# A change to a kernel

A Trainium2 kernel in raw Bass. Each change is traced through the code before it is run; then its result is given, and at the end why.

## The inputs

From the reference program:

~~~python
D_MODEL = 1024
BATCH = 1
SEQ = 256
DEPTH = 2
CHUNK = 64
HEAD_DIM = 64
N_MIX_HEADS = D_MODEL // HEAD_DIM
MEM_HEADS = 4
SELF_HEADS = N_MIX_HEADS - MEM_HEADS
SWA_KV_HEADS = 3
SWA_GROUP = SELF_HEADS // SWA_KV_HEADS
WINDOW = 128
WINDOW_CHUNKS = WINDOW // CHUNK
ROT_DIM = HEAD_DIM // 4
ROT_HALF = ROT_DIM // 2
ROPE_THETA = 500000.0
FOX_BLOCK = 128
MEM_LEN = 256
D_FF = ((8 * D_MODEL // 3 + 127) // 128) * 128
N_EXPERTS = 8
TOP_K = 2
EXPERT_BLOCK = 128
LN_EPS = 1e-5
NEG = -1e30
ATTN_SCALE = HEAD_DIM ** -0.5
DN_ALPHA = (2.0 * DEPTH) ** 0.25
DN_BETA = (8.0 * DEPTH) ** -0.25
N_SWA_LAYERS = (DEPTH + 1) // 2
N_FOX_LAYERS = DEPTH // 2
SWA_IN = (SELF_HEADS + 2 * SWA_KV_HEADS + MEM_HEADS) * HEAD_DIM
FOX_IN = (3 * SELF_HEADS + MEM_HEADS) * HEAD_DIM + SELF_HEADS
DEPTH_2 = 1
D_RWKV = D_MODEL // 2
RWKV_HEADS = D_RWKV // HEAD_DIM
DECAY_LORA = 64
ICL_LORA = 64
GATE_LORA = 128
RWKV_GN_EPS = 64e-5
D_MOBA = D_MODEL // 2
MOBA_HEADS = D_MOBA // HEAD_DIM
def setup_inputs(seed=0):
    out = dict(first_inputs(seed))
    for name, value in second_inputs(seed + 1).items():
        if name != "x":
            out[name + "_2"] = value
    return out
def setup_inputs(seed=0):
    import zlib
    import numpy as np
    out = dict(_drawn_inputs(seed))
    spreads = {}
    factors = {'attn_sinks': 8.0,
     'rwkv_w2_2': 4.504,
     'rwkv_a0_2': 5.219,
     'rwkv_k_k_2': 17.857,
     'rwkv_k_a_2': 3.344,
     'rwkv_ln_w_2': 4.49,
     'rwkv_ln_b_2': 16.306,
     'ssm_a_re_2': 200.0,
     'ssm_glu_b_2': 8.0,
     'gate_b_2': 5.072,
     'router_group_b_2': 12.861,
     'router_expert_b_2': 8.0,
     'ln2_b_2': 2.735,
     'ssm_a_im_2': 30.312,
     'ssm_b_re_2': 30.304,
     'ssm_b_im_2': 34.968,
     'ssm_c_re_2': 29.28,
     'ssm_c_im_2': 32.32,
     'ssm_log_dt_2': 27.4}
    for name, (base, spread) in spreads.items():
        noise = np.random.default_rng([zlib.crc32(name.encode()), seed]).standard_normal(out[name].shape)
        drawn = base * np.exp(spread * noise) if base else spread * noise
        out[name] = jnp.asarray(drawn.astype(out[name].dtype))
    for name, factor in factors.items():
        out[name] = (out[name] * factor).astype(out[name].dtype)
    return out
~~~

## The kernel

This version passes the check below. Parts that the changes do not touch are left out, as marked.

~~~python
from contextlib import ExitStack
import numpy as np
import concourse.bass as bass
from concourse import mybir
ALU = mybir.AluOpType
ACT = mybir.ActivationFunctionType
AX = mybir.AxisListType
F32 = mybir.dt.float32
I32 = mybir.dt.int32
U32 = mybir.dt.uint32
T = 256
D = 1024
DFF = 2816
NE1 = 8
NE2 = 32
CAPS = (80, 84, 60, 76, 64, 72, 68, 72)
# ... lines 17 to 23 left out
RING = 4
# ... lines 25 to 28 left out
SLOT = 4096
# ... lines 30 to 35 left out
def const_table():
# ... lines 37 to 64 left out
    parts["swa"] = np.concatenate([np.where(ok(q, k1), 0, NEG), np.where(ok(q + 128, k2), 0, NEG)], 1)
    parts["caus"] = np.concatenate([np.where(k1 <= q, 0, NEG), np.where(k2 <= q + 128, 0, NEG)], 1)
    parts["dist"] = np.concatenate([np.where(k1 <= q, k1 - q, NEG), np.where(k2 <= q + 128, k2 - q - 128, NEG)], 1)
# ... lines 68 to 78 left out
    parts["caps"] = np.broadcast_to(np.array(CAPS)[None, :], (128, NE1))
    parts["turns"] = np.broadcast_to(np.array(TURNS)[None, :], (128, NE1))
    cols, at, off = [], 0, {}
# ... lines 82 to 97 left out
class Sig:
# ... lines 99 to 101 left out
    def up(self, name):
        assert self.names[self.n] == name, (self.names[self.n], name)
        self.n += 1
        return self.sem, 1
    def at(self, name):
        return self.sem, self.place[name]
    def looped(self, names):
        n = len(names)
        assert self.names[self.n:self.n + n] == names, (self.names[self.n], names)
        self.n += n
# ... lines 112 to 114 left out
    def up(self, sig=None, name=None):
        if sig is None:
            self.n += 1
            self.last = (self.sem, self.n)
            return self.sem, 1
        self.last = sig.at(name)
        return sig.up(name)
class Chunks:
    def __init__(self, plan, slots, sems, where=None, pause=None, between=None):
        self.plan, self.slots, self.sems, self.taken, self.pause = plan, slots, sems, 0, pause
        self.value = []
        self.where = where or [i % len(slots) for i in range(len(plan))]
        count = {}
        for i, (name, src, n, free) in enumerate(plan):
            s = self.where[i]
            if i == pause:
                count = {k: count[k] + 16 * between[k] for k in count}
            count[s] = count.get(s, 0) + 16 * (src.shape[1] if len(src.shape) == 4 else 1)
            self.value.append((sems[s], count[s]))
    def dst(self, i):
        return self.slots[self.where[i]][:, 0:self.plan[i][2]]
    def before(self, i):
        first = self.pause if self.pause and i >= self.pause else 0
        return max((k for k in range(first, i) if self.where[k] == self.where[i]), default=None)
    def take(self, name):
        i = self.taken
        assert self.plan[i][0] == name, (self.plan[i][0], name)
        self.taken += 1
        return self.dst(i), self.value[i]
class Halves:
    def __init__(self, plan, slots, sems, base):
        self.plan, self.slots, self.sems, self.base, self.taken = plan, slots, sems, base, 0
    def parts(self, i):
        slot, src = self.slots[i % len(self.slots)], self.plan[i][1]
# ... lines 149 to 156 left out
    def take(self, name):
        i = self.taken
        assert self.plan[i][0] == name, (self.plan[i][0], name)
# ... lines 160 to 210 left out
def build(nc, dr, out, dbg=None):
    ctx = ExitStack()
    with ctx:
# ... lines 214 to 220 left out
        ringbuf = sb("ringbuf", RING * SLOT + 3072)
# ... lines 222 to 232 left out
        PB = [ctx.enter_context(nc.psum_tensor(f"pb{i}", [128, 512], F32)) for i in range(8)]
# ... lines 234 to 238 left out
        y3 = Y[:, :].rearrange("p (t n) -> p t n", t=2)
        xT = XT[:, :].rearrange("p (j t) -> p j t", j=8)
        def ar(at, *shape):
            n = int(np.prod(shape))
            assert at + n <= 24080, (at, n)
            a = AR[:, at:at + n]
            if len(shape) == 2:
                return a.rearrange("p (a b) -> p a b", a=shape[0])
            if len(shape) == 3:
                return a.rearrange("p (a b c) -> p a b c", a=shape[0], b=shape[1])
# ... lines 249 to 255 stand in the diff
        Vn = ar(3584, 2, 768)
        kmT, vmn = ar(5120, 2, T), ar(5632, 2, T)
        mixT, memT = ar(6144, 8, T), ar(8192, 8, T)
        WB = 10240
        rC, rS = ar(12800, T), ar(13056, T)
        rt1, rt2 = ar(13312, T), ar(13568, T)
        cumT, A2, B2 = ar(13824, T), ar(14080, 6, T), ar(17152, 6, T)
        hT = ar(10240, 22, T)
        RW = ar(0, 8, 36)
        nsink = SM[:, 34:46]
        f12, e12 = rt1[0:12, :], rt2[0:12, :]
        cum12, g12 = cumT[0:12, :], rC[0:12, :]
        G1, L1 = ar(512, 2, 8), ar(544, 2, 8)
        O1, gt1 = ar(576, 2, 2, 8), ar(640, 2, 2)
        pos1, over1, cnt1 = ar(672, 2, 8), ar(688, 2, 8), ar(704, 2, 8)
        flag1, flagf1 = IX[:, 32:33], SM[:, 850:851]
        PS, PG = [ar(1024 + 256 * (e % 2), 2, n) for e, n in enumerate(CAPS)], [ar(1536 + 256 * (e % 2), 2, n) for e, n in enumerate(CAPS)]
# ... lines 273 to 279 stand in the diff
        more, place, used = ar(736, 8, 8), ar(800, 8, 8), ar(864, 2, 8, 8)
        Gp, posp = SM[:, 80:96].rearrange("p (t k) -> p t k", t=2), SM[:, 96:112].rearrange("p (t k) -> p t k", t=2)
        held_of, full_of, whose = SM[:, 112:120], SM[:, 120:128], SM[:, 128:136]
        yaT, ybT, ycT = ar(0, 4, T), ar(1024, 4, T), ar(2048, 4, T)
        GT = ar(3072, EARLY, 3, T)
        zT = ar(6144, 14 * 257).rearrange("p (i t) -> p i t", i=14)
        W0 = 6144 + 14 * 257
        S0 = W0 + 9728
        LW = ar(S0 + 1280, 2, 512)
        E0 = W0 + 5632
# ... lines 290 to 317 left out
        s_ring = [sem(f"s_ring{i}") for i in range(RING)]
        s_ring2 = [sem(f"s_late{i}") for i in range(6)]
        ovG = sig("pass_over", [1, 2])
        oxP, oxA = sig("o2_turned", INST), sig("o2_turned_out", INST)
        DV, A, G = Own(sem("dve_own")), Own(sem("act_own")), Own(sem("pool_own"))
# ... lines 323 to 360 left out
        E8 = range(NE1)
# ... lines 362 to 366 left out
        inP = sig("exp_in", [(1, e, f, x) for e in E8 for f in range(11) for x in range(2)] + [(2, q, f) for q in Q8 for f in range(4)])
        siA = sig("exp_silu", [(1, e, f) for e in E8 for f in range(11)] + [(2, q) for q in Q8])
        hnD = sig("exp_hid", ["free"] + [(1, e, f) for e in E8 for f in range(11)] + [(2, q) for q in Q8])
# ... lines 370 to 372 left out
        dnP = sig("exp_out", [(1, e, f) for e in E8 for f in range(11)] + [(2, q, i) for q in Q8 for i in range(2)])
# ... lines 374 to 413 left out
        plan = []
        def add(name, a, frees):
            for i, f in enumerate(frees):
                plan.append((name, a[i], a.shape[2], f))
        def add_out(name, a, frees):
            for i, f in enumerate(frees):
                n = SLOT if i < 5 else SLOT // 2
                plan.append((name, a[i][:, 0:n], n, f))
        plan.append(("wkv", dr["wkv"][0], SLOT, kvP.at((0, "v"))))
# ... lines 423 to 425 left out
        plan.append(("wkv", dr["wkv"][1], SLOT, kvP.at((1, "v"))))
        add("wo", dr["wo"], [yP.at(("n0", 1, h)) for h in range(2)])
        ends = [len(plan)]
        add("fin", dr["fin"], [ffP.at(("h", 2 * i + 1)) for i in range(11)])
        add_out("fout", dr["fout"], [ffP.at(("c", i)) for i in range(5)] + [yP.at(("n1", 1, 1))])
        ends.append(len(plan))
        add("foqf", dr["foqf"], [fgP.at("f")])
        plan.append(("foT", dr["foT"][0], SLOT, pjP.at((1, 2))))
        add("fov", dr["fov"], [vP.at((1, 0, 1))])
        plan.append(("foT", dr["foT"][1], SLOT, pjP.at((1, 4))))
        plan.append(("foT", dr["foT"][2], SLOT, pjP.at((1, 6))))
        add("fov2", dr["fov2"], [vP.at((1, 1, 1))])
        plan += [("wo", dr["wo"][2 + h], SLOT, yP.at(("n2", 1, h))) for h in range(2)]
        ends.append(len(plan))
        add("u2", dr["u2"], [pjP.at((2, 1))])
        zt = [zP.at(ZO[3]), zP.at(ZO[7]), zP.at(ZO[11]), zP.at(ZO[13])]
        plan += [("z2", dr["z2"][i], SLOT, zt[i]) for i in range(2)]
        add("mqk2", dr["mqk2"], [pjP.at((2, 3)), pjP.at((2, 5))])
        add("mv2", dr["mv2"], [vP.at((2, 0, 1))])
        plan.append(("z2", dr["z2"][2], SLOT, zt[2]))
        add("z2b", dr["z2b"], [zt[3]])
        add("gate2", dr["gate2"], [egP.at((d, 2)) for d in range(EARLY)])
        ends.append(len(plan))
        add("glu", dr["glu"], [glP.at(3)])
        for d in range(8):
            if not all(kept(d, br) for br in range(3)):
                plan.append(("gate2", dr["gate2"][d], 3072, mgP.at((d, 2))))
            if d % 2 == 0:
                plan.append(("up2", dr["up2"][d // 2], 3072, mgP.at((d + 1, 2))))
        add("wo2", dr["wo2"], [yP.at(("n4", 1, h)) for h in range(2)])
        n1 = len(plan)
        plan2 = []
        for q in Q8:
            for i in range(4):
                plan2.append(("e2in", dr["e2in"][q, i], SLOT, inP.at((2, q, i))))
            for i in range(2):
                plan2.append(("e2out", dr["e2out"][q, i], SLOT, dnP.at((2, q, i))))
        slots1 = [ringbuf[:, i * SLOT:(i + 1) * SLOT] for i in range(RING)]
        nw = ends[3] + 2
        nu = [p[0] for p in plan].index("u2")
# ... lines 466 to 478 stand in the diff
        assert at_entry[1:] == [level - 16] * 3
# ... lines 480 to 503 stand in the diff
            class S:
                pass
            s = S()
            s.tag, s.ne, s.nf, s.kin, s.kout, s.G = tag, ne, nf, kin, kout, G_
            s.nc = 8 if by_dim else -(-nf // 4)
            plain = (0, 1, 2, 4, 5, 6) if by_dim else range(s.nc - 1)
            s.halves = [(tt, h) for h in range(2) for tt in range(2)] if by_dim else INST
            s.P = sig(tag + "_p", [(e, x, f) for e in range(ne) for x, m in (("h", range(nf)), ("c", plain)) for f in m])
            s.A = sig(tag + "_silu", [(e, f) for e in range(ne) for f in range(nf)])
            s.H = sig(tag + "_hid", [(e, f) for e in range(ne) for f in range(nf)])
# ... lines 514 to 523 left out
            s.plan = pl
            s.ns = 2
            s.ring = Chunks(pl, [ar(1024 + i * SLOT, SLOT) for i in range(s.ns)], [sem(f"{tag}_w{i}") for i in range(s.ns)])
# ... lines 527 to 529 left out
        def plan_o1(e):
            return ([(dr["ein"][e, i].rearrange("x p n -> p x n"), SLOT) for i in range(11)],
                    [(dr["eout"][e].rearrange("i p (k n) -> p i k n", k=2)[:, :, :, 128 * d:128 * d + 128], DFF) for d in range(8)])
        def plan_o2(e):
            q, j = e // 4, e % 4
            ein = dr["e2in"][q].rearrange("c p (k j n) -> p c k j n", k=2, j=4)[:, :, :, j, :]
            eo = dr["e2out"][q].rearrange("f p (j n) -> p f j n", j=4)[:, :, j, :]
            return [(ein, SLOT)], [(eo, 2048)]
        sec1 = section("o1", plan_o1, NE1, 22, "ein", "eout", over1, True)
# ... lines 539 to 632 left out
        RW2 = ringbuf[:, 2 * SLOT:4 * SLOT]
# ... lines 634 to 639 left out
        R.update(Uv=R["D2t"], SAv=R["P1"], Apn=R["N1"])
        R["ApT"] = F(R["Dl"])
        for n, o in (("PTI", "D2"), ("QW", "Du"), ("ST", "N1t")):
            R[n] = F(R[o]).rearrange("p (i c n) -> p i c n", i=2, c=4)
# ... lines 644 to 656 left out
        def tensor_program(pe):
# ... lines 658 to 668 left out
            def take(name, kt=8, ring=ring):
                w, at = ring.take(name)
# ... lines 671 to 694 left out
            def pieces(l):
                w3 = None
# ... lines 697 to 849 left out
            def ffn_out(kout, ci, f, nf, hT_, w3, nk):
# ... lines 851 to 874 left out
            w3 = take("fin")
            ins = by_tokens([PB[6 + i // 2][:, 256 * (i % 2):256 * (i % 2) + 256] for i in range(4)], [w3] * 4, (0, 256, 128, 384), "n0", "x1")
            ins[1].then_inc(*ffP.up(("h", 0)))
            ins[3].then_inc(*ffP.up(("h", 1)))
            for f in range(2, 22):
                if f % 2 == 0:
                    w3 = take("fin")
# ... lines 882 to 884 left out
                tile_T(PB[b][:, 0:256], w3, 8, (f % 2) * 128, 128, xT)
                tile_T(PB[b][:, 256:512], w3, 8, (2 + f % 2) * 128, 128, xT).then_inc(*ffP.up(("h", f)))
            for ci in range(4):
                w3 = take("fout", 4)
                for j in range(4):
                    f = 4 * ci + j
                    pe.wait_ge(*ffD.at(f))
                    for tt in range(2):
                        for h in range(2):
                            ins = pe.matmul(PB[2 * h + tt][:, :], hT[:, f, tt * 128:(tt + 1) * 128], w3[:, j, h * 512:(h + 1) * 512],
# ... lines 895 to 922 left out
            def gather(m, e, free, PS_, PG_, XG_):
                n = PS_[e].shape[2]
                pe.wait_ge(*seD.at((m, e)))
                for q in range(2):
                    b = 6 + q
                    pe.wait_ge(*free[q])
                    for k in range(4):
                        dt_ = 4 * q + k
                        for tt in range(2):
                            for h_ in HALF if m == 1 else WHOLE:
                                ins = pe.matmul(PB[b][h_, k * n:(k + 1) * n], x3[:, tt, dt_ * 128 + h_.start:dt_ * 128 + h_.stop], PS_[e][:, tt, :],
# ... lines 934 to 949 left out
            def gather1(e, free):
                n = CAPS[e]
                pe.wait_ge(*seD.at((1, e)))
                for q in range(2):
                    pe.wait_ge(*free[q])
                    for k in range(4):
                        dt_ = 4 * q + k
                        for tt in range(2):
                            for h_ in HALF:
                                ins = pe.matmul(PB[6 + q][h_, k * n:(k + 1) * n], x3[:, tt, dt_ * 128 + h_.start:dt_ * 128 + h_.stop], PS[e][:, tt, :],
                                                start=tt == 0, stop=tt == 1)
                    ins.then_inc(*gaP.up((1, e, q)))
            def gates_turn(e, free):
                pe.wait_ge(*free)
                for tt in range(2):
                    ins = pe.transpose(PB[2][0:CAPS[e], tt * 128:(tt + 1) * 128], PG[e][:, tt, :], ident)
                ins.then_inc(*pgP.up((1, e)))
            slot_ranks(1, NE1, cnt1)
# ... lines 968 to 971 left out
            def turn(e, free):
                pe.wait_ge(*ytD.at((e, 10)))
                for h in range(2):
                    pe.wait_ge(*free[h])
                    for k in range(4):
                        ins = pe.transpose(PB[6 + h][0:CAPS[e], k * 128:(k + 1) * 128], YT[e][:, 4 * h + k, :], ident)
# ... lines 978 to 983 left out
                for tt, h in SCAT:
                    if (tt, h) == (1, 1):
                        pe.wait_ge(*acD.at((1, e, 0, 0)))
                    one(SCAT[(tt, h)][:, :], PGT[e][:, tt * 128:(tt + 1) * 128], YS[e][:, h * 512:(h + 1) * 512]).then_inc(*saP.up((1, e, tt, h)))
            def s5_turn(src, free, ready, done):
                pe.wait_ge(*bzD.at(ready))
                for k in range(2):
                    pe.wait_ge(*free[k])
                    for q in range(4):
# ... lines 993 to 1003 stand in the diff
                for x in range(2):
                    pe.wait_ge(*in_there(11 * e + f, x))
# ... lines 1006 to 1017 stand in the diff
                return ytD.at(step_of(s - 1) if s else "scaled")
            def down(e, f):
                pe.wait_ge(*hnD.at((1, e, f)))
# ... lines 1021 to 1027 stand in the diff
                    assert hnD.at((1, e, f0 - 1))[1] == read_before(e, f0 - 1)[1]
# ... lines 1029 to 1050 stand in the diff
                up(e, 0)
                if e:
                    down(e - 1, 10)
                if e == NE1 - 1:
                    s5_turn(Z.rearrange("p k (q n) -> p (k q) n", q=4), [acD.at((1, e - 2, 0, 1)), acD.at((1, e - 2, 1, 0))], "z", btP)
                elif e >= 2:
# ... lines 1057 to 1064 stand in the diff
                    gates_turn(e + 1, acD.at((1, e - 2, 1, 1)) if e >= 2 else pgA.at((1, e)))
# ... lines 1066 to 1079 stand in the diff
            def turned_again():
                for k, (tt, h) in enumerate(INST):
                    for jj in range(4):
                        j = 4 * h + jj
                        ins = pe.transpose(PB[4 + k][:, jj * 128:jj * 128 + 128], x3[:, tt, j * 128:(j + 1) * 128], ident)
                    ins.then_inc(*oxP.up((tt, h)))
                pe.wait_ge(*oxA.at((1, 1)))
            def overflow(s, flag, n, last):
                pe.wait_ge(*flD.at(n))
                with pe.register("flag_pe_" + s.tag) as reg:
                    pe.reg_load(reg, flag)
                    with pe.If_ne(reg, 0):
                        pe.wait_ge(*last)
                        pe.sem_inc(bars[n - 1], 1)
# ... lines 1094 to 1096 left out
                        for e in range(s.ne):
                            for f in range(s.nf):
                                if f % 2 == 0 and s.nc == 8:
                                    w, at = s.ring.take(s.kin)
                                    pe.wait_ge(*at)
                                    gate3, up3 = [w[:, 2048 * x:2048 * x + 2048].rearrange("p (j n) -> p j n", j=8) for x in range(2)]
                                elif f % 2 == 0:
                                    w3 = take(s.kin, 8, s.ring)
                                    gate3, up3 = w3[:, :, 0:256], w3[:, :, 256:512]
# ... lines 1106 to 1112 left out
                            if s.nc == 8:
                                for d in range(8):
                                    w3 = take(s.kout, s.nf, s.ring)
                                    for tt in range(2):
                                        if d % 4 == 0 and e:
                                            pe.wait_ge(*s.acc.at((e - 1, tt, d // 4)))
                                        for f in range(s.nf):
                                            pe.wait_ge(*s.H.at((e, f)))
                                            ins = pe.matmul(PB[2 * (d // 4) + tt][:, (d % 4) * 128:(d % 4) * 128 + 128],
                                                            s.hT[:, f, tt * 128:(tt + 1) * 128], w3[:, f, :], start=f == 0, stop=f == s.nf - 1)
# ... lines 1123 to 1128 left out
                            while f < s.nf:
                                nk = min(4, s.nf - f)
                                w3 = take(s.kout, nk, s.ring)
                                for j, tt in ffn_out(s.kout, ci, f, s.nf, s.hT, w3, nk):
                                    pe.wait_ge(*s.H.at((e, f + j)))
                                    for h in range(2):
                                        if f + j == 0 and e:
                                            pe.wait_ge(*s.acc.at((e - 1, tt, h)))
                                        ins = pe.matmul(PB[2 * h + tt][:, :], s.hT[:, f + j, tt * 128:(tt + 1) * 128],
                                                        w3[:, j, h * 512:(h + 1) * 512], start=f + j == 0, stop=f + j == s.nf - 1)
# ... lines 1139 to 1145 left out
            overflow(sec1, flag1[0:1, :], 1, saP.at((1, NE1 - 1, 1, 1)))
            normed_tile("n3", "x4", 0)
            w3 = take("u2")
            ins = by_tokens([PB[4 + i // 2][:, 256 * (i % 2):256 * (i % 2) + 256] for i in range(4)], [w3] * 4, (0, 128, 256, 384), "n3", "x4")
            ins[1].then_inc(*pjP.up((2, 0)))
            ins[3].then_inc(*pjP.up((2, 1)))
            def projections():
                for p in range(2, 6):
                    if p % 2 == 0:
                        w3 = take("mqk2")
                    b = 4 + p % 2
                    pe.wait_ge(*pjA.at((2, p - 2)))
                    for i in range(2):
                        o = 256 * (p % 2) + 128 * i
                        for j in range(8):
                            ins = pe.matmul(PB[b][:, i * 256:i * 256 + 256], w3[:, j, o:o + 128], xT[:, j, :], start=j == 0, stop=j == 7)
# ... lines 1162 to 1165 left out
                w3 = take("mv2")
                for tt in range(2):
                    pe.wait_ge(*pjA.at((2, 4 + tt)))
                    for j in range(8):
                        ins = pe.matmul(PB[4 + tt][:, :], xT[:, j, tt * 128:(tt + 1) * 128], w3[:, j, :], start=j == 0, stop=j == 7)
# ... lines 1171 to 1193 left out
            def z_steps(first_, last_):
                for k in range(first_, last_):
                    if k % 4 == 0:
                        z_steps.w3 = take("z2" if k < 12 else "z2b")
                    w3 = z_steps.w3
# ... lines 1199 to 1203 left out
                    for j in range(8):
                        o = 128 * (k % 4)
                        ins = pe.matmul(z_bank(k)[:, 0:256], w3[:, j, o:o + 128], xT[:, j, :], start=j == 0, stop=j == 7)
# ... lines 1207 to 1220 left out
            def early_gates():
                for d in range(EARLY):
                    w3 = take("gate2")
                    for br in range(3):
                        pe.wait_ge(*(egA.at((d, br - 1)) if br else egA.at((d - 1, 2)) if d else zR.at(ZO[13])))
                        for j in range(8):
                            ins = pe.matmul(PB[5][:, 0:256], w3[:, j, br * 128:(br + 1) * 128], xT[:, j, :], start=j == 0, stop=j == 7)
# ... lines 1228 to 1285 left out
            def rw_second(j):
# ... lines 1287 to 1298 left out
                def prod(b, l, r, x):
                    for n_ in range(8):
                        for h_ in HALF:
                            ins = one(PB[b][h_, n_ * 64:n_ * 64 + 64], l[h_, n_, :], r[h_, n_, :] if r is not None else c["i64"][h_, :])
# ... lines 1303 to 1358 left out
                for n_, i, p, tt in INST2:
                    for h_ in HALF:
                        ins = one(PB[3][h_, n_ * 64:n_ * 64 + 64], R["LakT"][h_, n_, :], n.Vn[h_, i, tt, 64 * p:64 * p + 64])
# ... lines 1362 to 1365 left out
                for n_, i, p, tt in INST2:
                    for h_ in HALF:
                        ins = one(PB[2][h_, n_ * 64:n_ * 64 + 64], R["MT"][h_, n_, :], n.An[h_, i, tt, 64 * p:64 * p + 64])
# ... lines 1369 to 1449 left out
            w3 = take("glu", 4)
            pe.wait_ge(*ydD.at(3))
            for i in range(4):
                b = 4 + i
                pe.wait_ge(*(r3A.at(1), egA.at((EARLY - 1, 2)), r1D.at((1, "bons")), sqD.at(3))[i])
                tile_T(PB[b][:, 0:256], w3, 4, i * 128, 128, ycT)
                tile_T(PB[b][:, 256:512], w3, 4, (4 + i) * 128, 128, ycT).then_inc(*glP.up(i))
            n = 0
            u5 = None
            for d in range(8):
                if not all(kept(d, br) for br in range(3)):
                    g3 = take("gate2")
                if d % 2 == 0:
                    w, at = ring.take("up2")
# ... lines 1464 to 1490 left out
            for q in Q8:
# ... lines 1492 to 1495 left out
                if q >= 2:
                    pe.wait_ge(*hnD.at((2, q - 2)))
                for ci in range(4):
# ... lines 1499 to 1505 left out
                    ins.then_inc(*inP.up((2, q, ci)))
# ... lines 1507 to 1510 left out
                pe.wait_ge(*hnD.at((2, q)))
# ... lines 1512 to 1519 left out
                for f in range(2):
# ... lines 1521 to 1527 left out
                    ins.then_inc(*dnP.up((2, q, f)))
            scatter(2, NE2 // 4 - 1, PGT2, YS2)
            overflow(sec2, flag2[0:1, :], 2, saP.at((2, NE2 // 4 - 1, 1, 1)))
        def vector_program(v):
# ... lines 1532 to 1535 left out
            def tt_(o, a, b, op):
                return v.tensor_tensor(o, a, b, op)
# ... lines 1538 to 1833 left out
            def ordered():
                ranks, total = PB[3][:, 0:16].rearrange("p (t k) -> p t k", t=2), PB[3][:, 16:24]
                io = c["iota"][:, 0:NE1]
                across = lambda a_: a_.unsqueeze(1).to_broadcast([128, NE1, NE1])
                down_ = lambda a_: a_.unsqueeze(2).to_broadcast([128, NE1, NE1])
                v.scalar_tensor_tensor(key, total, float(NE1), io, ALU.mult, ALU.subtract).then_inc(*DV.up())
# ... lines 1840 to 1846 left out
                tt_(place, across(before), down_(c["turns"]), ALU.is_equal).then_inc(*DV.up())
# ... lines 1848 to 1852 left out
                v.tensor_copy(IX[:, 40:40 + NE1], whose).then_inc(*DV.up(flD, "order"))
# ... lines 1854 to 1863 left out
                tt_(over1, ranks, held_of.unsqueeze(1).to_broadcast([128, 2, NE1]), ALU.is_ge).then_inc(*DV.up())
# ... lines 1865 to 1872 left out
            def select1(e):
# ... lines 1874 to 1876 left out
                for tt in range(2):
                    v.tensor_scalar(PS[e][:, tt, :], c["iota"][:, 0:CAPS[e]], at[:, tt, e:e + 1], None, ALU.is_equal).then_inc(*DV.up())
# ... lines 1879 to 1881 left out
            def summed(s):
                e, f = step_of(s)
                v.wait_ge(*dnP.at((1, e, f)))
# ... lines 1885 to 1887 left out
                for h in range(2):
                    part, got = F(YT[e][:, 4 * h:4 * h + 4, :]), PB[h][:, 0:4 * CAPS[e]]
# ... lines 1890 to 1893 left out
            def rows_of(e):
# ... lines 1895 to 1897 left out
                v.tensor_copy(YS[e][:, 512:1024], PB[7][0:CAPS[e], :]).then_inc(*DV.up(ysD, (1, e)))
            b2 = v_["br1"].unsqueeze(1).to_broadcast([128, 2, 8])
            v.wait_ge(*rtP.at(1))
            tt_(L1, PB[7][:, 0:16].rearrange("p (t k) -> p t k", t=2), b2, ALU.add).then_inc(*DV.up(hnD, "free"))
            v.memset(key, 0.0).then_inc(*DV.up(ytD, "free"))
            top2(1, L1, 8, O1, gt1, 256)
            slots(1, NE1, O1, G1, gt1, pos1, cnt1)
            v.wait_ge(*DV.last)
            select1(0)
            gathered(1, 0, XG, None)
            ordered()
            v.tensor_scalar(Y[:, :], X[:, :], ALPHA1, None, ALU.mult).then_inc(*DV.up(ytD, "scaled"))
            v.wait_ge(*DV.last)
            select1(1)
# ... lines 1912 to 1927 stand in the diff
                    if f == 4 and e == NE1 - 1:
                        scattered(1, e - 1)
                        s5_output()
                    if f == 7 and e == 0:
                        s5_coefficients()
                    if f == 7 and e:
                        next(matrices, None)
                        next(matrices, None)
                if e and e + 1 < NE1:
                    scattered(1, e - 1)
            summed(11 * NE1 - 1)
            rows_of(NE1 - 1)
            scattered(1, NE1 - 1)
# ... lines 1941 to 2060 left out
                v.scalar_tensor_tensor(n.AT, n.AT, -1.0, n.Wm, ALU.mult, ALU.mult).then_inc(*up("at"))
# ... lines 2062 to 2083 left out
            def rw_second(j):
# ... lines 2085 to 2091 left out
                def plus(dst, b, other, x):
                    v.wait_ge(*pe_(x))
                    tt_(F(dst), F(other), PB[b][:, :], ALU.add).then_inc(*up(x))
                def take(dst, b, x):
                    v.wait_ge(*pe_(x))
                    v.tensor_copy(F(dst), PB[b][:, :]).then_inc(*up(x))
# ... lines 2098 to 2282 left out
            for q in Q8:
                hn = HN2[q % 2]
                v.wait_ge(*siA.at((2, q)))
                tt_(hn, hn, PB[4 + q % 2][:, 256:512], ALU.mult).then_inc(*DV.up(hnD, (2, q)))
# ... lines 2287 to 2290 left out
                if q + 1 < NE2 // 4:
                    gathered(2, q + 1, XG2, inP.at((2, q - 1, 3)) if q else None)
                v.wait_ge(*dnP.at((2, q, 1)))
# ... lines 2294 to 2299 left out
        def scalar_program(a):
# ... lines 2301 to 2307 left out
            def proj(l, pair, dsts):
                a.wait_ge(*pjP.at((l, pair)))
                for k, (dst, scale) in enumerate(dsts):
                    ins = copy(dst, PB[4 + pair % 2][:, k * 256:k * 256 + 256], scale)
                ins.then_inc(*A.up(pjA, (l, pair)))
# ... lines 2313 to 2392 left out
            def overflow(s, flag, n):
                a.wait_ge(*flD.at(n))
                with a.register("flag_a_" + s.tag) as reg:
                    a.reg_load(reg, flag)
                    with a.If_ne(reg, 0):
                        a.wait_ge(*A.last)
                        a.sem_inc(bars[n - 1], 1)
# ... lines 2400 to 2406 left out
                        for e in range(s.ne):
                            for f in range(s.nf):
# ... lines 2409 to 2413 left out
                                a.activation(s.hT[:, f, :], PB[4 + f % 4][:, 0:256], ACT.Silu)
# ... lines 2415 to 2429 left out
            for f in range(22):
                a.wait_ge(*ffP.at(("h", f)))
                a.activation(hT[:, f, :], PB[4 + (f + 2) % 4][:, 0:256], ACT.Silu).then_inc(*A.up(ffA, f))
# ... lines 2433 to 2448 left out
            def left_half(m, e, last, YS_):
                a.wait_ge(*dnP.at((m, e, last)))
# ... lines 2451 to 2462 left out
            a.dma_start(c5, dr["s5c"]).then_inc(s_b5, 16)
            warm(33, ACT.Exp).then_inc(*A.up())
            top2(1, 256)
            gates_turned(1, 0, PGT)
            def rows_of(e):
                a.wait_ge(*tuP.at((1, e, 0)))
                if e:
                    a.wait_ge(*saP.at((1, e - 1, 1, 1)))
                copy(YS[e][:, 0:512], PB[6][0:CAPS[e], :]).then_inc(*A.up(ysA, (1, e)))
# ... lines 2472 to 2485 stand in the diff
            rows_of(NE1 - 1)
            overflow(sec1, flag1[0:1, :], 1)
            norm("n3", "x4")
            a.wait_ge(*lnX.at(("n3", 1, 1)))
            a.dma_start(F(LW), dr["lora"]).then_inc(s_lora, 16)
            for p in range(2):
                proj(2, p, [(ycT[:, j, :], None) for j in (2 * p, 2 * p + 1)])
            def projections():
                for p in range(2, 6):
# ... lines 2495 to 2603 left out
            def rw_second(j):
                n = Pairs(j)
                def take(dst, b, x):
                    a.wait_ge(*r2P.at((j, x)))
                    copy(dst if len(dst.shape) == 2 else F(dst), PB[b][:, :]).then_inc(*A.up(r2A, (j, x)))
# ... lines 2609 to 2674 left out
            for q in Q8:
                a.wait_ge(*inP.at((2, q, 3)))
                if q:
                    a.wait_ge(*tuP.at((2, q - 1)))
                a.activation(HN2[q % 2], PB[4 + q % 2][:, 0:256], ACT.Silu).then_inc(*A.up(siA, (2, q)))
# ... lines 2680 to 2682 left out
                if q:
                    a.wait_ge(*dnP.at((2, q - 1, 1)))
# ... lines 2685 to 2690 left out
        def gpsimd_program(g):
# ... lines 2692 to 2697 left out
            for h_ in (0, 64):
                g.memset(A2[h_:h_ + 2, :, :], 1.0)
                ins = g.memset(B2[h_:h_ + 2, :, :], 1.0)
# ... lines 2701 to 2743 left out
            def overflow(s, flag, n, m):
                g.wait_ge(*flD.at(n))
                with g.register("flag_g_" + s.tag) as reg:
                    g.reg_load(reg, flag)
                    with g.If_ne(reg, 0):
                        g.wait_ge(*G.last)
                        g.wait_ge(*acD.at((m, 7, 1, 1)))
                        g.sem_inc(bars[n - 1], 1)
# ... lines 2752 to 2764 left out
                g.sem_inc(*ovG.up(n))
# ... lines 2766 to 2776 left out
        def sync_program(sp):
            at = [0]
            def chunk():
                i = at[0]
                k = ring.before(i)
                if k is not None:
                    sp.wait_ge(*plan[k][3])
                elif i >= nu:
                    sp.wait_ge(*loop_free[where[i]])
                sp.dma_start(ring.dst(i), plan[i][1]).then_inc(ring.value[i][0], 16)
                at[0] += 1
            def chunks_to(i):
                while at[0] < i:
                    chunk()
            def expert_at(e):
                if e == 0:
                    return slice(0, 1)
                sp.wait_ge(*flD.at("order"))
                return bass.ds(sp.value_load(IX[0:1, 40 + e:41 + e], min_val=1, max_val=NE1 - 1), 1)
            def load_in(who, s):
                f = s % 11
                for x in range(2):
# ... lines 2799 to 2811 stand in the diff
                sp.wait_ge(*lnX.at((st, 1, 1)))
            def overflow(s, flag, n):
                sp.wait_ge(*flD.at(n))
                with sp.register("flag_s_" + s.tag) as reg:
                    sp.reg_load(reg, flag)
                    with sp.If_ne(reg, 0):
                        sp.sem_inc(bars[n - 1], 1)
                        sp.wait_ge(bars[n - 1], 4)
                        for i, (_, src, n_, _) in enumerate(s.plan):
                            if i >= s.ns:
                                sp.wait_ge(*s.plan[i - s.ns][3])
                            dst, sem_ = s.ring.dst(i), s.ring.value[i][0]
                            if len(src.shape) == 4:
                                d4 = dst.rearrange("p (a b n) -> p a b n", a=src.shape[1], b=src.shape[2])
                                for k in range(src.shape[1]):
                                    sp.dma_start(d4[:, k], src[:, k]).then_inc(sem_, 16)
                            elif len(src.shape) == 3:
                                sp.dma_start(dst.rearrange("p (a n) -> p a n", a=src.shape[1]), src).then_inc(sem_, 16)
                            else:
                                sp.dma_start(dst, src).then_inc(sem_, 16)
                        sp.wait_ge(*s.acc.at((s.ne - 1, 1, 1)))
# ... lines 2833 to 2839 stand in the diff
            chunks_to(1)
            sp.dma_start(x3, dr["x"].rearrange("a (t p) d -> p (a t) d", p=128)).then_inc(s_x, 16)
            chunks_to(2)
            sp.dma_start(POS[:, :], dr["pos"]).then_inc(s_p, 16)
            sp.dma_start(CST[:, 128:], dr["cst"][:, 128:]).then_inc(s_c, 16)
            sp.dma_start(VC[:, :], dr["vec"]).then_inc(s_v, 16)
            chunks_to(RING)
            gains(0, GB[:, :])
            for k, st in enumerate(("n0", "n1", "n2")):
                chunks_to(min(ends[k] + RING, ends[2]))
                if k == 2:
                    load_in(expert_at(0), 0)
# ... lines 2852 to 2859 stand in the diff
            for e in range(NE1):
# ... lines 2861 to 2869 stand in the diff
            chunks_to(nu + RING)
            overflow(sec1, flag1[0:1, :], 1)
            chunks_to(nw)
            sp.wait_ge(*r3D.at((0, "out")))
            sp.wait_ge(*r2D.at((1, "yy")))
            chunks_to(nw + 2)
            sp.wait_ge(*r3D.at((1, "out")))
            for i in range(4):
                load2(i)
            chunks_to(n1)
            sp.wait_ge(*mgA.at(BESIDE[-1]))
            gains(4, GB[:, :])
            for i in range(RING):
                sp.wait_ge(*plan[n1 - RING + i][3])
# ... lines 2884 to 2924 left out
def layout(I):
    I = {k: np.asarray(a) for k, a in I.items()}
    r = lambda a, b: np.arange(a, b)
    A = {}
# ... lines 2929 to 2948 left out
    A["ein"] = np.stack([np.stack([cols(w, [g[0:256], g[256:512]]) for g in pairs(DFF)]) for w in I["w_exp_in"][0]])
    A["eout"] = np.stack([rowsk(w, 2) for w in I["w_exp_out"][0]])
# ... lines 2951 to 2958 left out
    up = np.stack([I["w_up_rwkv_2"][0], I["w_up_moba_2"][0], I["w_up_ssm_2"][0]])
# ... lines 2960 to 2995 left out
def program(nc, arrays, dbg=()):
    dr = {n: nc.dram_tensor("in_" + n, a.shape, mybir.dt.from_np(a.dtype), kind="ExternalInput").ap() for n, a in arrays.items()}
# ... lines 2998 to 3008 left out
~~~

## The check

Each version is built for the chip and then run in the instruction-level simulator with its race detector on. The run must end, and the outputs must be finite and agree with the reference within bounds. A version can fail by a data race, a semaphore race, a deadlock, NaN or inf, wrong values, a read of memory that it has not written, or a refusal by the build. The simulator fills memory that was never written with NaN and refuses most reads of bytes that still belong to an earlier tile. The race detector takes semaphore waits and drains, with what follows from them, as order. Queue order serves between TensorE's matmuls and transposes, except in the row-tile case below; on another engine it does not order a compute instruction's write after an earlier compute instruction's read, whatever the distance. It also counts as data races, when nothing orders them, two engines on one PSUM bank and 32-partition quadrant, reads included; two matmuls from different row tiles of one tiling mode into one bank and quadrant; and two Pool instructions in which different Q7 cores both read or both write the same 16 partitions, the cores being counted from each operand's start partition. A wait on an engine's compute instruction covers its earlier compute instructions. Most reads of SBUF or PSUM bytes last written under another tensor's name are refused, padding included.

## Change 1, to the kernel above

~~~diff
--- before.py
+++ after.py
@@ -249,7 +249,7 @@
             return a
         F = lambda a: a.rearrange("p a b -> p (a b)")
         SCAT = {(0, 0): PB[2], (0, 1): PB[6], (1, 0): PB[7], (1, 1): PB[2]}
-        UP = (PB[4], PB[5], PB[3])
+        UP = (PB[4], PB[5])
         mem = ar(18900, 2, D)
         qT, kT = ar(0, 6, T), ar(1536, 6, T)
         qcT = ar(3072, 2, T)
@@ -273,7 +273,7 @@
         PGT = [ar(2048 + 256 * (e % 3), 256)[0:n, :] for e, n in enumerate(CAPS)]
         MC = max(CAPS)
         XG = [ar(2816 + 8 * MC * (e % 2), 8, n) for e, n in enumerate(CAPS)]
-        HID = [[ar(2816 + 16 * MC + 2 * MC * k, 2, n) for k in range(3)] for n in CAPS]
+        HID = [[ar(2816 + 16 * MC + 2 * MC * k, 2, n) for k in range(2)] for n in CAPS]
         YT = [ar(2816 + 22 * MC + 8 * MC * (e % 2), 8, n) for e, n in enumerate(CAPS)]
         YS = [ar(2816 + 38 * MC, 1024)[0:n, :] for n in CAPS]
         key, before = SM[:, 64:72], SM[:, 72:80]
@@ -466,13 +466,13 @@
         where = [i % RING for i in range(nu)] + [0, 2, 3] + [(1 + i) % 2 for i in range(nw - nu - 3)]
         where += [(2 + i) % RING for i in range(n1 - nw)]
         NS1 = 11 * NE1
-        fills = [len(range(k, NS1, 3)) for k in range(3)]
-        ring = Chunks(plan, slots1, s_ring, where, ends[2], (fills[2], fills[0] + 1, fills[1] + 1, fills[2] + 1))
+        fills = NS1 // 2
+        ring = Chunks(plan, slots1, s_ring, where, ends[2], (0, fills + 1, fills + 1, fills + 1))
         assert nu == ends[2]
-        IN1 = [[ringbuf[:, 2048 * k:2048 * k + 2048] for k in pair] for pair in ((2, 3), (4, 5), (0, 1))]
-        OUT1 = [ringbuf[:, 2048 * k:2048 * k + 2048] for k in (8, 6, 7)]
-        in_sem = [(s_ring2[0], s_ring[1]), (s_ring2[1], s_ring[2]), (s_ring2[2], s_ring[0])]
-        out_sem = [s_ring2[3], s_ring2[4], s_ring[3]]
+        IN1 = [[ringbuf[:, 2048 * k:2048 * k + 2048] for k in pair] for pair in ((2, 3), (4, 5))]
+        OUT1 = [ringbuf[:, 2048 * k:2048 * k + 2048] for k in (8, 6)]
+        in_sem = [(s_ring2[0], s_ring[1]), (s_ring2[1], s_ring[2])]
+        out_sem = [s_ring2[2], s_ring[3]]
         cleared = [plan[max(i for i in range(nu) if where[i] == k)][3] for k in range(RING)]
         at_entry = [max(v for s_, v in ring.value[0:nu] if s_ is s_ring[k]) for k in range(RING)]
         level = at_entry[0]
@@ -480,24 +480,24 @@
         def step_of(s):
             return s // 11, s % 11
         def in_there(s, x):
-            return in_sem[s % 3][x], level + 16 * (s // 3 + 1)
+            return in_sem[s % 2][x], level + 16 * (s // 2 + 1)
         def out_there(s):
-            return out_sem[s % 3], level + 16 * (s // 3 + 1)
+            return out_sem[s % 2], level + 16 * (s // 2 + 1)
         def in_free(s, x):
-            if s < 3:
-                return cleared[(1, 2, 0)[s]]
-            return inP.at((1, *step_of(s - 3), x))
+            if s < 2:
+                return cleared[(1, 2)[s]]
+            return inP.at((1, *step_of(s - 2), x))
         def out_free(s):
-            if s < 3:
+            if s < 2:
                 return cleared[3] if s else None
-            return dnP.at((1, *step_of(s - 3)))
-        loop_free = [inP.at((1, NE1 - 1, 9, 1)), inP.at((1, NE1 - 1, 10, 1)), inP.at((1, NE1 - 1, 8, 1)), dnP.at((1, NE1 - 1, 9))]
+            return dnP.at((1, *step_of(s - 2)))
+        loop_free = [cleared[0], inP.at((1, NE1 - 1, 9, 1)), inP.at((1, NE1 - 1, 10, 1)), dnP.at((1, NE1 - 1, 10))]
         late = [[ar(24080 - (i + 1) * SLOT, SLOT)] for i in range(3)]
         late.append([ar(24080 - 3 * SLOT - HALF_SLOT, HALF_SLOT), CST[:, CT.shape[1] - HALF_SLOT:CT.shape[1]]])
         late += [[slots1[where[n1 - RING + i]]] for i in range(RING)]
         late += [[ar(24080 - 4 * SLOT - HALF_SLOT, SLOT)], [XT[:, :], GB[:, :]]]
         last = [where[n1 - RING + i] for i in range(RING)]
-        filled = [level + 16 * n for n in fills + fills[0:2]] + [0]
+        filled = [level + 16 * fills] * 3 + [0] * 3
         base = filled[0:4] + [max(n_ for s_, n_ in ring.value if s_ is s_ring[k]) for k in last] + filled[4:]
         ring2 = Halves(plan2, late, s_ring2[0:4] + [s_ring[k] for k in last] + s_ring2[4:], base)
         def section(tag, plan_, ne, nf, kin, kout, G_, by_dim):
@@ -993,11 +993,11 @@
                         ins = pe.transpose(PB[6 + k][:, q * 128:q * 128 + 128], src[:, 4 * k + q, :], ident)
                     ins.then_inc(*done.up(k))
             def up_half(e, f, x):
-                w3, n = IN1[(11 * e + f) % 3][x].rearrange("p (j n) -> p j n", j=8), CAPS[e]
+                w3, n = IN1[(11 * e + f) % 2][x].rearrange("p (j n) -> p j n", j=8), CAPS[e]
                 for t in (2 * x, 2 * x + 1):
                     for k in range(8):
                         for h_ in HALF:
-                            ins = pe.matmul(UP[f % 3][h_, t * n:(t + 1) * n], w3[:, k, (t % 2) * 128 + h_.start:(t % 2) * 128 + h_.stop],
+                            ins = pe.matmul(UP[f % 2][h_, t * n:(t + 1) * n], w3[:, k, (t % 2) * 128 + h_.start:(t % 2) * 128 + h_.stop],
                                             XG[e][:, k, :], start=k == 0, stop=k == 7)
                 return ins
             def up(e, f):
@@ -1006,12 +1006,12 @@
                     up_half(e, f, x).then_inc(*inP.up((1, e, f, x)))
             def down_rows(e, f):
                 s, n = 11 * e + f, CAPS[e]
-                w3 = OUT1[s % 3].rearrange("p (k n) -> p k n", k=2)
+                w3 = OUT1[s % 2].rearrange("p (k n) -> p k n", k=2)
                 for d in range(8):
                     for k in range(2):
                         for h_ in HALF:
                             o = d * 128 + h_.start
-                            ins = pe.matmul(PB[d // 4][h_, (d % 4) * n:(d % 4 + 1) * n], w3[:, k, o:o + 64], HID[e][s % 3][:, k, :], start=k == 0, stop=k == 1)
+                            ins = pe.matmul(PB[d // 4][h_, (d % 4) * n:(d % 4 + 1) * n], w3[:, k, o:o + 64], HID[e][s % 2][:, k, :], start=k == 0, stop=k == 1)
                 return ins
             def read_before(e, f):
                 s = 11 * e + f
@@ -1021,7 +1021,7 @@
                 pe.wait_ge(*out_there(11 * e + f))
                 pe.wait_ge(*read_before(e, f))
                 down_rows(e, f).then_inc(*dnP.up((1, e, f)))
-            def threes(e, f0, turns):
+            def twos(e, f0, turns):
                 s0 = 11 * e + f0
                 with pe.register(f"hid{e}_{f0}") as hid, pe.register(f"in{e}_{f0}") as landed, pe.register(f"out{e}_{f0}") as out_landed:
                     pe.reg_mov(hid, hnD.at((1, e, f0 - 1))[1])
@@ -1029,22 +1029,22 @@
                     pe.reg_mov(landed, in_there(s0, 0)[1])
                     pe.reg_mov(out_landed, out_there(s0 - 1)[1])
                     with pe.Fori(0, turns, 1):
-                        for f in range(f0, f0 + 3):
+                        for f in range(f0, f0 + 2):
                             s = 11 * e + f
                             for x in range(2):
-                                pe.wait_ge(in_sem[s % 3][x], landed)
+                                pe.wait_ge(in_sem[s % 2][x], landed)
                                 up_half(e, f, x).then_inc(inP.sem, 1)
-                            if s % 3 == 2:
+                            if s % 2:
                                 pe.reg_add(landed, landed, 16)
                             pe.wait_ge(hnD.sem, hid)
                             pe.wait_ge(ytD.sem, hid)
-                            pe.wait_ge(out_sem[(s - 1) % 3], out_landed)
+                            pe.wait_ge(out_sem[(s - 1) % 2], out_landed)
                             down_rows(e, f - 1).then_inc(dnP.sem, 1)
-                            if (s - 1) % 3 == 2:
+                            if (s - 1) % 2:
                                 pe.reg_add(out_landed, out_landed, 16)
                             pe.reg_add(hid, hid, 1)
-                inP.looped([(1, e, f, x) for f in range(f0, f0 + 3 * turns) for x in range(2)])
-                dnP.looped([(1, e, f - 1) for f in range(f0, f0 + 3 * turns)])
+                inP.looped([(1, e, f, x) for f in range(f0, f0 + 2 * turns) for x in range(2)])
+                dnP.looped([(1, e, f - 1) for f in range(f0, f0 + 2 * turns)])
             for e in range(NE1):
                 for q in range(2):
                     pe.wait_ge(*xgD.at((1, e, q)))
@@ -1057,8 +1057,6 @@
                     gather1(e + 1, [acD.at((1, e - 2, 0, 1)), acD.at((1, e - 2, 1, 0))])
                 elif e:
                     gather1(e + 1, [xgD.at((1, e, 0)), xgD.at((1, e, 1))])
-                up(e, 1)
-                down(e, 0)
                 if e == 0:
                     gather1(1, [xgD.at((1, 0, 0)), xgD.at((1, 0, 1))])
                 if e + 1 < NE1:
@@ -1066,14 +1064,14 @@
                 if e:
                     turn(e - 1, [xgD.at((1, e + 1, h)) if e + 1 < NE1 else btA.at(h) for h in range(2)])
                 if e + 1 < NE1:
-                    threes(e, 2, 3)
+                    twos(e, 1, 5)
                     if e:
                         scatter1(e - 1, pgA.at((1, e + 1)))
                 else:
-                    threes(e, 2, 1)
+                    twos(e, 1, 2)
                     scatter1(e - 1, acD.at((1, e - 2, 1, 1)))
                     s5_turn(dup, [acD.at((1, e - 1, 0, 1)), acD.at((1, e - 1, 1, 0))], "dup", ctP)
-                    threes(e, 5, 2)
+                    twos(e, 5, 3)
             down(NE1 - 1, 10)
             turn(NE1 - 1, [ctD.at(0), ctD.at(1)])
             scatter1(NE1 - 1, acD.at((1, NE1 - 2, 1, 1)))
@@ -1912,16 +1910,16 @@
             for e in range(NE1):
                 for f in range(11):
                     v.wait_ge(*siA.at((1, e, f)))
-                    hn, n = F(HID[e][(11 * e + f) % 3]), CAPS[e]
-                    tt_(hn, hn, UP[f % 3][:, 2 * n:4 * n], ALU.mult).then_inc(*DV.up(hnD, (1, e, f)))
+                    hn, n = F(HID[e][(11 * e + f) % 2]), CAPS[e]
+                    tt_(hn, hn, UP[f % 2][:, 2 * n:4 * n], ALU.mult).then_inc(*DV.up(hnD, (1, e, f)))
                     if f or e:
                         summed(11 * e + f - 1)
                     if f == 0 and e:
                         if e + 1 < NE1:
                             gathered(1, e + 1, XG, inP.at((1, e - 1, 10, 1)))
-                    if f == 1 and e == 0:
+                    if f == 0 and e == 0:
                         gathered(1, 1, XG, None)
-                    if f == 1 and e:
+                    if f == 0 and e:
                         rows_of(e - 1)
                     if f == 4 and e + 2 < NE1:
                         select1(e + 2)
@@ -2472,14 +2470,14 @@
             for e in range(NE1):
                 for f in range(11):
                     a.wait_ge(*inP.at((1, e, f, 1)))
-                    a.activation(F(HID[e][(11 * e + f) % 3]), UP[f % 3][:, 0:2 * CAPS[e]], ACT.Silu).then_inc(*A.up(siA, (1, e, f)))
+                    a.activation(F(HID[e][(11 * e + f) % 2]), UP[f % 2][:, 0:2 * CAPS[e]], ACT.Silu).then_inc(*A.up(siA, (1, e, f)))
                     if f == 0 and e == NE1 - 1:
                         for k in range(2):
                             a.wait_ge(*btP.at(k))
                             copy(BBt[:, k, :], PB[6 + k][:, :]).then_inc(*A.up(btA, k))
-                    if f == 1 and e + 1 < NE1:
+                    if f == 0 and e + 1 < NE1:
                         gates_turned(1, e + 1, PGT)
-                    if f == 1 and e:
+                    if f == 0 and e:
                         rows_of(e - 1)
                     if f == 7 and e == 0:
                         s5_coefficients()
@@ -2799,13 +2797,13 @@
                     sp.wait_ge(*in_free(s, x))
                     if s < 2 and x:
                         sp.sem_inc(in_sem[s][1], 16)
-                    sp.dma_start(IN1[s % 3][x], dr["ein"][who, f, x].rearrange("o p n -> (o p) n")).then_inc(in_sem[s % 3][x], 16)
+                    sp.dma_start(IN1[s % 2][x], dr["ein"][who, f, x].rearrange("o p n -> (o p) n")).then_inc(in_sem[s % 2][x], 16)
             def load_out(who, s):
                 if out_free(s):
                     sp.wait_ge(*out_free(s))
-                if s == 2:
-                    sp.sem_inc(out_sem[2], 16)
-                sp.dma_start(OUT1[s % 3], dr["eout"][who, s % 11].rearrange("o p n -> (o p) n")).then_inc(out_sem[s % 3], 16)
+                if s == 1:
+                    sp.sem_inc(out_sem[1], 16)
+                sp.dma_start(OUT1[s % 2], dr["eout"][who, s % 11].rearrange("o p n -> (o p) n")).then_inc(out_sem[s % 2], 16)
             def gains(k, dst):
                 sp.dma_start(dst, dr["gb"][k]).then_inc(s_g, 16)
             def normed(st):
@@ -2833,7 +2831,7 @@
             def load2(i):
                 for dst, src in ring2.parts(i):
                     sp.dma_start(dst, src).then_inc(ring2.sem(i), 16)
-            for k in range(5):
+            for k in range(3):
                 sp.sem_inc(s_ring2[k], level)
             sp.dma_start(CST[:, 0:128], dr["cst"][:, 0:128]).then_inc(s_i, 16)
             sp.dma_start(mem, dr["mem"].rearrange("a (t p) d -> p (a t) d", p=128)).then_inc(s_m, 16)
@@ -2852,8 +2850,6 @@
                     load_out(expert_at(0), 0)
                     load_in(expert_at(0), 1)
                     load_out(expert_at(0), 1)
-                    load_out(expert_at(0), 2)
-                    load_in(expert_at(0), 2)
                 normed(st)
                 gains(k + 1, gains_of("n%d" % (k + 1)))
             before_ = expert_at(0)
@@ -2861,9 +2857,9 @@
                 who = expert_at(e)
                 for f in range(11):
                     s = 11 * e + f
+                    if s >= 2:
+                        load_in(who, s)
                     if s >= 3:
-                        load_in(who, s)
-                    if s >= 4:
                         load_out(who if f else before_, s - 1)
                 before_ = who
             load_out(before_, NS1 - 1)
~~~

### Trace

1. The hunks in order:
- `UP` drops `PB[3]`, leaving PB[4] and PB[5].
- `HID` goes from 3 buffers to 2.
- `fills`, `between`, `IN1`, `OUT1`, `in_sem`, `out_sem`, `loop_free`, `filled` and the `*_there`/`*_free` functions go from period 3 to period 2.
- `up_half`, `down_rows` and `threes` become period 2, with `threes` renamed `twos`.
- The PE expert loop loses `up(e, 1)` and `down(e, 0)` and calls `twos(e, 1, 5)`, or 2 + 3 turns for e=7.
- DVE and ACT index `f % 2` and `s % 2`. The f==1 work moves to f==0.
- SP presets three semaphores, prefetches steps 0 and 1, then loads in from s=2 and out from s-1=2.

2. Ring space. `IN1[0]` is columns 4096..8191 (slot 1) and `IN1[1]` is 8192..12287 (slot 2). `OUT1[0]` starts at 16384 and runs to 18431, inside 4*4096+3072=19456. `OUT1[1]` starts at 12288 (slot 3). `in_free` for s=0,1 gives `cleared[1]` and `cleared[2]`, and `out_free(1)` gives `cleared[3]`. The slots match.

3. Semaphore levels. Are the counts consistent? s_ring[1..3] enter at level-16, and `sem_inc(..., 16)` lifts each to level. `in_sem[s][1]` does it for s=0,1 and `out_sem[1]` at s==1. s_ring2[0..2] are preset to level by `range(3)`. There are 88 steps, 44 per buffer. Step 0 waits for level+16 and step 87 for level+16*44. `between` is (0, 45, 45, 45): 44 fills plus the one lift. s_ring[0] is untouched, so 0. `filled` is level+704 three times, then 0. All agree.

4. Registers of `twos(e, 1, 5)`. For e=0, s0=1: `landed`=level+16. s=1 waits for it and adds 16, then s=2 waits for level+32=`in_there(2)`. `out_landed` starts at `out_there(0)`=level+16; s-1=1 waits for level+16 and then adds. For e=1, s0=12: `landed`=level+16*7. s=12 is even, so no add; s=13 waits for level+16*7 and adds; s=14 needs level+16*8. For out, s-1=11 waits for level+96 on buffer 1 and adds, and s-1=12 waits for level+112. Two steps per turn keep the parity. For e=7, turns 2 and 3 cover f=1..4 and 5..10. `looped` receives 20 `inP` names per expert for ten steps. Correct.

5. HID with two buffers. ACT writes `HID[e][s % 2]` after `inP(s)`. The last reader is `down_rows(s-2)`, issued on PE before up(s): the order is up(s-1), down(s-2), up(s), and at a boundary it is up(11), down(10), up(12). A wait on an engine's compute instruction covers its earlier compute instructions, so the old read is finished.

6. Moved work and cycles. For e=0, PE runs up(0,0), gather1(1), gates_turn(1), then `twos`. DVE at f=0 multiplies and then copies the gather, with select1(1) done before its loop. For e=1 to 6, DVE at f=0 runs `summed` of (e-1,10), `gathered`, then `rows_of(e-1)`. PE has issued down(e-1,10), the gather and `turn` before `twos`, and `turn` waits for ytD (e-1,10) and xgD (e+1,h), both produced before `rows_of`. At e=7 ACT does btA before `rows_of`, which is the order `turn` needs. No cycle shows.

7. SP order. `load_in(s)` waits for `inP` of s-2, and `load_out(s-1)` waits for dnP of s-3. PE can reach both with the loads already issued. At the tail, slot 1 waits for f=9 (s=86, even), slot 2 for f=10 (s=87), slot 3 for dnP of s=87, and slot 0 for `cleared[0]`. These are the true last readers.

8. Two PSUM banks inside an expert: does up(f) overwrite unread results of f-2? The iteration of f-1 waits `pe.wait_ge(hnD.sem, hid)` for (e,f-2) before down(f-2). DVE's multiply of f-2 follows `siA` of f-2, so ACT and DVE have both finished with that bank. This closes for f=2..10. For f=1, PB[5] was last used by (e-1,9), whose hnD was awaited before down(e-1,9). Closed.

9. Two PSUM banks across experts. The index is `UP[f % 2]`, not `s % 2`. Step (e-1,10) uses UP[0]=PB[4] and step (e,0) uses UP[0]=PB[4] as well. Under the old period, 10%3=1 gave PB[5] and 0 gave PB[4], so adjacent steps differed. What now stands between up(e-1,10) and up(e,0)? The last loop iteration waits for hnD of (e-1,9), not of (e-1,10). The wait for (e-1,10) is in `down(e - 1, 10)`, which comes after `up(e, 0)`.

10. Could another wait cover it for e>=2? `scatter1(e-2, ...)` ends expert e-1 on PE and waits for `acD.at((1, e-2, 0, 0))` before its last product. DVE calls `scattered(1, e-2)` after its f loop of expert e-1, hence after the multiply of (e-1,10). The body of `scattered` is left out, but if it raises acD, these boundaries are ordered.

11. For e=1 that cover is missing: `twos(0, 1, 5)` is followed by `if e: scatter1`, skipped at e=0. PE next waits only for `xgD.at((1, 1, q))`, which DVE raises in `gathered(1, 1, XG, None)` at f==0 of expert 0, long before (0,10). Then `up(1, 0)` waits only for `in_there(11, x)`. SP issued that DMA after `in_free(11, x)`=inP of (0,9,x), and its earlier waits reach at most dnP of step 7. None implies that silu(0,10) or the multiply of (0,10) has run.

12. The accesses follow. PE's up(0,10) raises inP. ACT reads PB[4] columns 0..159 for Silu, and DVE then reads PB[4] columns 160..319. Meanwhile PE passes down_rows(0,9) and writes up(1,0) into PB[4] from column 0, on partitions 0..127. The Trainium skill's PSUM page says TensorE writing a bank × quadrant while ScalarE or VectorE reads it is a collision and must be semaphore-guarded; nothing guards it here. The data could also be overwritten before the multiply reads the up half.

13. Weighing: loads, counts, HID and the moved work hold. The unordered PB[4] rewrite at the boundary between expert 0 and expert 1 is on the unconditional path and lacks an ordering edge on every schedule. Wrong values are only a timing-dependent consequence. The forecast is that the race detector reports PE's write against the ACT or DVE read of PB[4].

Verdict before the run: it fails with a data race (chance of passing: 4 in 100).

### Result

The version failed with a data race.

~~~text
PsumBankConflict: PSUM bank conflict (core 0): PE WRITE(pb4) and the earlier Activation READ(pb4) both use PSUM bank 4, partitions 0-31, and nothing orders them: the earlier instruction is Activation instruction #212 and engine PE is only synchronized with Activation instructions through #211.
Prior Instruction I-3362 : ACT Activation wait:S[exp_in]>=22 out=[dt.float32@arena_set+4160:[[24080, 128], [1, 160]]] in=[dt.float32@pb4_set:[[512, 128], [1, 160]], 0, 1, 0] func=ActivationFunctionType.Silu  update:S[exp_silu]++1
Current Instruction I-11809 :  PE Matmult wait:S[s_late1]>=240 out=[dt.float32@pb4_set:[[512, 64], [1, 84]]] in=[dt.float32@arena_set+3488:[[24080, 128], [1, 84]], dt.float32@ringbuf_set+8192:[[19456, 128], [1, 64]]] start_tensor_calc=True stop_tensor_calc=False tile_size=(128, 64) tile_position=(0, 0) 
~~~

## Trying a fix

Step 9 found it, with steps 11 and 12: the PE write I-11809 to pb4 is up(1, 0), and Activation instruction #212, I-3362, is the Silu of (0, 10), covered only through #211. Indexing UP by the running step separates neighbours.

~~~diff
--- before.py
+++ after.py
@@ -998,5 +998,5 @@
                     for k in range(8):
                         for h_ in HALF:
-                            ins = pe.matmul(UP[f % 2][h_, t * n:(t + 1) * n], w3[:, k, (t % 2) * 128 + h_.start:(t % 2) * 128 + h_.stop],
+                            ins = pe.matmul(UP[(11 * e + f) % 2][h_, t * n:(t + 1) * n], w3[:, k, (t % 2) * 128 + h_.start:(t % 2) * 128 + h_.stop],
                                             XG[e][:, k, :], start=k == 0, stop=k == 7)
                 return ins
@@ -1912,5 +1912,5 @@
                     v.wait_ge(*siA.at((1, e, f)))
                     hn, n = F(HID[e][(11 * e + f) % 2]), CAPS[e]
-                    tt_(hn, hn, UP[f % 2][:, 2 * n:4 * n], ALU.mult).then_inc(*DV.up(hnD, (1, e, f)))
+                    tt_(hn, hn, UP[(11 * e + f) % 2][:, 2 * n:4 * n], ALU.mult).then_inc(*DV.up(hnD, (1, e, f)))
                     if f or e:
                         summed(11 * e + f - 1)
@@ -2471,5 +2471,5 @@
                 for f in range(11):
                     a.wait_ge(*inP.at((1, e, f, 1)))
-                    a.activation(F(HID[e][(11 * e + f) % 2]), UP[f % 2][:, 0:2 * CAPS[e]], ACT.Silu).then_inc(*A.up(siA, (1, e, f)))
+                    a.activation(F(HID[e][(11 * e + f) % 2]), UP[(11 * e + f) % 2][:, 0:2 * CAPS[e]], ACT.Silu).then_inc(*A.up(siA, (1, e, f)))
                     if f == 0 and e == NE1 - 1:
                         for k in range(2):
~~~

Step s now shares a bank only with s-2. Before up(e, 0), the last turn has waited for hnD of (e-1, 9); before up(e, 1), down(e-1, 10) has waited for (e-1, 10). Each turn covers two steps, so the unrolled bank choice stays valid, and no count changes. The last step moves to PB[5], which later code reuses behind the expert sums. The main risk is a second fault in the moved gather and turn work, partly in left-out lines. Chance of passing: 83 in 100.

The patched version passed the check.

The passing run confirms the repair across the whole expert loop, but neither the PE, DVE and ACT lines separately nor any boundary alone; the patched version was not run on a chip. It cures the fault: no wait is added and two banks stay. "only with s-2" is false: a step shares its bank with all steps of its parity, s-2 being the nearest. TensorE's later reuse of `PB[5]` is ordered by printed lines: `down(NE1 - 1, 10)` waits for hnD of the last step, whose multiply follows its Silu.

## Why change 1 failed

TensorE may rewrite a bank and quadrant only when waits or drains, with what follows from them, order the write after every earlier access there, read or write, by another engine. The Trainium skill's PSUM page gives the rule that decides this: a TensorE write overlapping a ScalarE or VectorE access in one bank and quadrant is a collision, whatever the columns; on a chip it raises an error, and a colliding read mostly returns wrong data.

Before the change, `UP[f % 3]` gave f=0 `PB[4]`, last used by (e-1, 9), whose hnD the last turn of `threes` in expert e-1 had awaited before `up(e, 0)`.

The trace in hindsight. Steps 9, 11 and 12 decided it: the same bank at the boundary, no cover at e=1, and the right access pair. The first run settles the boundary from expert 0 to expert 1 against ACT's read. The overlap with DVE's multiply is unordered by the same argument but is not named in the message. Step 10 rested on the left-out body of `scattered`, so whether later boundaries were ordered in the failing version stays open. The patched version leaves the counts, registers, HID and loads of steps 3, 4, 5 and 7 alone, and its pass agrees with them.

To carry over. When a rotation of PSUM banks is shortened and indexed inside a group, compare the last step of one group with the first of the next: with 11 steps and 2 banks they coincide, and the wait that frees the bank must come before the new group's first matmul into that bank.
